# A change to a kernel

A Trainium2 kernel in raw Bass. Each change is traced through the code before it is run; then its result is given, and at the end why.

## The inputs

From the reference program:

~~~python
D_MODEL = 1024
BATCH = 1
SEQ = 512
DEPTH = 2
ATT_WIDTH = D_MODEL // 2
ATT_DIM = 64
ATT_HEADS = ATT_WIDTH // ATT_DIM
ATT_KV_HEADS = 2
KV_WIDTH = ATT_KV_HEADS * ATT_DIM
ROPE_DIM = ATT_DIM // 4
ROPE_THETA = 500000.0
CMP_BLOCK = 32
CMP_STRIDE = 16
SEL_BLOCK = 64
SEL_TOPK = 16
WINDOW = 512
Q_BLOCK = 128
FORCE_BONUS = 1.0e4
M_WIDTH = D_MODEL - ATT_WIDTH
M_HEADS = 4
M_DIM = M_WIDTH // M_HEADS
M_CHUNK = 64
M_CONV = 4
D_FF = ((8 * D_MODEL // 3 + 127) // 128) * 128
FFN_CONV = 3
RMS_EPS = 1e-6
IN_SIZES = (ATT_WIDTH, KV_WIDTH, KV_WIDTH, KV_WIDTH, KV_WIDTH, KV_WIDTH, KV_WIDTH,
            3 * ATT_HEADS, 2 * M_WIDTH, M_WIDTH, 2 * M_HEADS, M_WIDTH)
IN_COLS = sum(IN_SIZES)
kernel_name = 'hybrid_nsa_mlstm_convffn_adaln'
_drawn_inputs = setup_inputs
def setup_inputs(seed: int = 0) -> dict:
    key = jax.random.key(seed)
    ks = jax.random.split(key, 24)
    n = jax.random.normal
    L_ = DEPTH
    x = n(ks[0], (BATCH, SEQ, D_MODEL), jnp.float32)
    c = n(ks[1], (BATCH, D_MODEL), jnp.float32)
    offset = jax.random.randint(ks[2], (BATCH, 1), 0, 4096, dtype=jnp.int32)
    positions = offset + jnp.arange(SEQ, dtype=jnp.int32)[None, :]
    f_bias = jnp.linspace(3.0, 6.0, M_HEADS, dtype=jnp.float32)[None, :] + 0.1 * n(ks[3], (L_, M_HEADS))
    i_bias = 0.1 * n(ks[4], (L_, M_HEADS))
    return {
        'x': x,
        'c': c,
        'positions': positions,
        'norm1_g': 1.0 + 0.05 * n(ks[5], (L_, D_MODEL)),
        'norm2_g': 1.0 + 0.05 * n(ks[6], (L_, D_MODEL)),
        'ada_w': n(ks[7], (L_, D_MODEL, 6 * D_MODEL)) * (0.5 * D_MODEL ** -0.5),
        'ada_b': 0.02 * n(ks[8], (L_, 6 * D_MODEL)),
        'w_in': n(ks[9], (L_, D_MODEL, IN_COLS)) * D_MODEL ** -0.5,
        'cmp_pos': 0.1 * n(ks[10], (L_, 2, CMP_BLOCK, ATT_DIM)),
        'cmp_w1': n(ks[11], (L_, 2, CMP_BLOCK * ATT_DIM, ATT_DIM)) * (CMP_BLOCK * ATT_DIM) ** -0.5,
        'cmp_w2': n(ks[12], (L_, 2, ATT_DIM, ATT_DIM)) * ATT_DIM ** -0.5,
        'att_norm_g': 1.0 + 0.05 * n(ks[13], (L_, ATT_WIDTH)),
        'm_conv_w': n(ks[14], (L_, M_CONV, 2 * M_WIDTH)) * M_CONV ** -0.5,
        'm_conv_b': 0.02 * n(ks[15], (L_, 2 * M_WIDTH)),
        'm_gate_b': jnp.concatenate([i_bias, f_bias], axis=-1),
        'm_norm_g': 1.0 + 0.05 * n(ks[16], (L_, M_WIDTH)),
        'w_out': n(ks[17], (L_, D_MODEL, D_MODEL)) * D_MODEL ** -0.5,
        'ffn_up': n(ks[18], (L_, D_MODEL, 2 * D_FF)) * D_MODEL ** -0.5,
        'ffn_conv_w': n(ks[19], (L_, FFN_CONV, D_FF)) * FFN_CONV ** -0.5,
        'ffn_conv_b': 0.02 * n(ks[20], (L_, D_FF)),
        'ffn_down': n(ks[21], (L_, D_FF, D_MODEL)) * D_FF ** -0.5,
        'final_g': 1.0 + 0.05 * n(ks[22], (D_MODEL,)),
    }
def setup_inputs(seed=0):
    import zlib
    import numpy as np
    out = dict(_drawn_inputs(seed))
    spreads = {}
    factors = {'norm2_g': 2.8, 'att_norm_g': 3.295, 'm_conv_b': 8.0, 'm_norm_g': 3.756, 'ffn_conv_b': 8.0}
    for name, (base, spread) in spreads.items():
        noise = np.random.default_rng([zlib.crc32(name.encode()), seed]).standard_normal(out[name].shape)
        drawn = base * np.exp(spread * noise) if base else spread * noise
        out[name] = __import__('jax').numpy.asarray(drawn.astype(out[name].dtype))
    for name, factor in factors.items():
        out[name] = (out[name] * factor).astype(out[name].dtype)
    return out
~~~

## The kernel

This version passes the check below. Parts that the changes do not touch are left out, as marked.

~~~python
from contextlib import ExitStack
import numpy as np
import concourse.bass as bass
from concourse import mybir
dt = mybir.dt
F32, F32R, BF16 = dt.float32, dt.float32r, dt.bfloat16
ALU = mybir.AluOpType
ACT = mybir.ActivationFunctionType
AX = mybir.AxisListType
P = 128
D = 1024
T = 512
L = 2
KD = D // P
TT = T // P
F = 2816
KF = F // P
NH, DH, NG = 8, 64, 2
R = NH // NG
MH, MD = 4, 128
MC, FC = 4, 3
HALF = 8
CB, CS = 32, 16
# ... lines 24 to 33 left out
PARS = [("ada_b", 48), ("norm1_g", KD), ("norm2_g", KD), ("m_conv_w", 4 * KD), ("cmp_pos", CB),
        ("ffn_conv_b", KF), ("m_conv_b", KD), ("ffn_conv_w", 3 * KF), ("att_norm_g", KD // 2),
# ... lines 36 to 38 left out
U_QKV, U_MV, U_MO, U_MQK, U_OUT, U_UP, U_DOWN, UNITS = 0, 6, 8, 10, 14, 18, 40, 52
SLOT = 2048
RAW, HI = 3, 2
AUNITS = 24
ARING = 4
EARLY = 8
DOWN_K = [(0, 8), (8, 15), (15, 22)]
BODY = 6
LOOPED = KF // BODY * BODY
CREDIT = 2
PB = 5
NJ = 16
J_K, J_X = 8, 12
T_BANK = (4, 5, 7, 6)
# ... lines 53 to 58 stand in the diff
          att_norm_g, m_conv_w, m_conv_b, m_gate_b, m_norm_g, w_out, ffn_up, ffn_conv_w,
          ffn_conv_b, ffn_down, final_g, out):
    ctx = ExitStack()
    with ctx:
        cursor = [16512]
        def place(name, shape, dtype=F32, at=None):
            size = int(np.prod(shape[1:])) * (2 if dtype == BF16 else 4)
            if at is None:
                at = cursor[0]
                cursor[0] += (size + 31) // 32 * 32
            return nc.alloc_sbuf_tensor_at(name, shape, dtype, offset=at)
        xT = place("xT", [P, KD, T])
# ... lines 71 to 73 left out
        w_raw = place("w_raw", [P, RAW, SLOT])
        w_lo = place("w_lo", [P, RAW, SLOT], F32R, at=raw_at)
        w_hi = place("w_hi", [P, HI, SLOT], F32R)
# ... lines 77 to 79 left out
        asum = place("asum", [P, 2, T], at=hm_at)
# ... lines 81 to 85 left out
        ones = place("ones", [P, P])
        eps = place("eps", [P, 1])
        par_all = place("par_all", [P, 4, P])
        par = place("par", [P, NPAR])
        cact = place("cact", [P, KD])
# ... lines 91 to 95 left out
        gate_b = place("gate_b", [MH, L, 2])
        ada_at = cursor[0]
        a_raw = place("a_raw", [P, 2, SLOT])
        union = cursor[0]
        hid_hi = place("hid_hi", [P, KF, T], F32R)
        hid_lo = place("hid_lo", [P, KF, T], F32R)
# ... lines 102 to 105 left out
            def place(self, name, shape, dtype=F32):
                size = (int(np.prod(shape[1:])) * 4 + 31) // 32 * 32
                t = place(name, shape, dtype, at=self.at)
                self.at += size
                assert self.at <= self.stop, (name, self.at - self.stop)
                return t
        mix = Region(union, end)
        tok_at = mix.at
        tok = mix.place("tok", [P, NJ, TT, P])
        qk = place("qk", [P, NJ, T], F32R, at=tok_at)
        mw = place("mw", [P, 3, T], at=tok_at)
        mws = place("mws", [P, 2, W_ALL], at=tok_at + 3 * T * 4)
        v_sw = mix.place("v_sw", [P, TT, 2, NG, DH + 1])
        v_m = mix.place("v_m", [P, TT, MH, MD + 1])
        mixt_at = mix.at
        mixt = mix.place("mixt", [P, TT, D])
        a_mix = place("a_mix", [P, 2, SLOT], at=mixt_at)
        a_slot = [a_raw[:, 0, :], a_raw[:, 1, :], a_mix[:, 0, :], a_mix[:, 1, :]]
        mqk_at = mix.at
        mqk = mix.place("mqk", [P, 2 * MH, T])
        xab = place("xab", [P, 4, 2, CS // 2 * NCP], at=mqk_at)
        w1 = place("w1", [P, 2, CB // 2, DH], at=mqk_at + 8192)
        arow = mix.place("arow", [MH, T])
        late = mix.at
        pt = mix.place("pt", [P, 2, 2, T])
# ... lines 131 to 136 stand in the diff
        pos_i = place("pos_i", [P, TT], dt.int32, at=late + 4096)
        ang = place("ang", [P, TT, HALF], at=late + 4096 + 64)
        angn = place("angn", [P, TT, HALF], at=late + 4096 + 64 + 128)
        posf = place("posf", [P, TT], at=late + 4096 + 64 + 256)
        invf = place("invf", [P, HALF], at=late + 4096 + 64 + 288)
        over = place("over", [P, TT, HALF], at=late + 4096 + 64 + 320)
        att = Region(ada_at, union)
        ib, fb, fe, brow = (att.place(n, [MH, T]) for n in ("ib", "fb", "fe", "brow"))
# ... lines 145 to 162 left out
        ssq2 = att.place("ssq2", [P, TT, NH + MH])
        sqj = att.place("sqj", [P, MD])
        ffn = Region(ada_at, union)
        fy = ffn.place("fy", [P, 2, T])
        ft = ffn.place("ft", [P, 2, T])
        psum = ctx.enter_context(nc.psum_tensor("psum", [P, 8, T], F32))
        bank = [psum[:, i, :] for i in range(8)]
        def sem(name):
# ... lines 171 to 176 stand in the diff
        s_const, s_ang, s_sin = sem("s_const"), sem("s_ang"), sem("s_sin")
        s_prT, s_pall, s_cact, s_xT = sem("s_prT"), sem("s_pall"), sem("s_cact"), sem("s_xT")
        s_hi, s_lo, s_used = sem("s_hi"), sem("s_lo"), sem("s_used")
        s_aused, s_mod = sem("s_aused"), sem("s_mod")
        s_sqa, s_sql, s_ss, s_rt = sem("s_sqa"), sem("s_sql"), sem("s_ss"), sem("s_rt")
        s_hm, s_hhi, s_hlo = sem("s_hm"), sem("s_hhi"), sem("s_hlo")
        s_proj = sem("s_proj")
        s_qev, s_pev, s_mvev, s_moev = (sem(n) for n in ("s_qev", "s_pev", "s_mvev", "s_moev"))
        s_vone = sem("s_vone")
        s_cv1, s_cv2, s_cv3 = sem("s_cv1"), sem("s_cv2"), sem("s_cv3")
        s_rope = sem("s_rope")
        s_ift, s_ib, s_ln, s_rows, s_col, s_acol = (sem(n) for n in
                                                    ("s_ift", "s_ib", "s_ln", "s_rows", "s_col", "s_acol"))
        s_tp, s_thi, s_tev = sem("s_tp"), sem("s_thi"), sem("s_tev")
        s_hid, s_hids, s_cmp, s_cmpev = sem("s_hid"), sem("s_hids"), sem("s_cmp"), sem("s_cmpev")
        s_cS, s_csub, s_cexp, s_cT, s_cTev, s_cO, s_cev = (sem(n) for n in (
            "s_cS", "s_csub", "s_cexp", "s_cT", "s_cTev", "s_cO", "s_cev"))
        s_gat = sem("s_gat")
        s_S, s_nm, s_ST, s_exp, s_PV = (sem(n) for n in ("s_S", "s_nm", "s_ST", "s_exp", "s_PV"))
        s_nr, s_nrow = sem("s_nr"), sem("s_nrow")
        s_gated, s_comb, s_asq = sem("s_gated"), sem("s_comb"), sem("s_asq")
        s_mS, s_mW, s_mWS = sem("s_mS"), sem("s_mW"), sem("s_mWS")
        s_mO, s_mev = sem("s_mO"), sem("s_mev")
        s_rt2, s_rh, s_mixa, s_mixm = sem("s_rt2"), sem("s_rh"), sem("s_mixa"), sem("s_mixm")
        s_mT, s_mhi, s_mlo = sem("s_mT"), sem("s_mhi"), sem("s_mlo")
        s_xu = sem("s_xu")
        s_y1, s_y2, s_z, s_fv, s_fhi, s_flo = (sem(n) for n in (
            "s_y1", "s_y2", "s_z", "s_fv", "s_fhi", "s_flo"))
        s_fin, s_yT, s_yev = sem("s_fin"), sem("s_yT"), sem("s_yev")
# ... lines 206 to 214 left out
        def unit_used(eng, l, u):
            eng.wait_ge(s_used, l * UNITS + (u + 1 + CREDIT))
# ... lines 217 to 233 left out
        loads, where, tile_rows = [], {}, []
        for i, tile in enumerate(tiles):
            row = 0
            for name, src in tile:
                loads.append((i, row, src))
                where[name] = i * P + row
                row += src.shape[0]
            assert row <= P
            tile_rows.append(row)
        CROW, FROW = where["c"], where["final_g"]
        step_of = {name: n for name, n in PARS}
        step_of["ffn_conv_w"] = where["ffn_conv_w1"] - where["ffn_conv_w"]
        @block.sync
        def _(sp):
            for t in range(TT):
# ... lines 249 to 254 stand in the diff
                    sp.dma_start(dst, src).then_inc(s_w[u % RAW], 16)
            def slot(u, k, n):
                return w_raw[:, u % RAW, 0:k * n].rearrange("p (k n) -> p k n", k=k)
            def load_rows(l, u, w, col, n):
                half = (u % 2) * 4
                src = w.rearrange("l (k p) n -> l p k n", p=P)
                for i in range(2):
                    yield (slot(u, 4, n)[:, 2 * i:2 * i + 2, :],
                           src[l, :, half + 2 * i:half + 2 * i + 2, col:col + n])
            def load_cols(l, u, w, col, k0, k1):
                src = w.rearrange("l (k p) n -> l p k n", p=P)
# ... lines 266 to 277 stand in the diff
                elif u < 6:
                    half = (u % 2) * 4
                    src = w_in.rearrange("l (k p) n -> l p k n", p=P)
                    dst = slot(u, 4, 288)
                    load(l, u, [(dst[:, :, 0:280], src[l, :, half:half + 4, 1024:1304]),
                                (dst[:, :, 280:288], src[l, :, half:half + 4, C_IF:C_IF + 8])])
                elif u < U_MQK:
                    load(l, u, load_rows(l, u, w_in, C_MV if u < U_MO else C_MO, 512))
                else:
                    load(l, u, load_cols(l, u, w_in, C_MQK + (u - U_MQK) * 256, 0, KD))
            def load_up(l, u, j):
                src = ffn_up.rearrange("l (k p) n -> l p k n", p=P)
                dst = w_raw[:, u % RAW, :].rearrange("p (k n) -> p k n", k=KD)
# ... lines 291 to 308 stand in the diff
                for u in range(RAW, U_OUT):
                    load_w_in(l, u)
# ... lines 311 to 317 stand in the diff
                with sp.Fori(0, LOOPED // BODY) as i:
                    for s in range(BODY):
                        u = U_UP + s
                        sp.wait_ge(s_used, l * UNITS + i * BODY + (slot_need(u) + CREDIT))
                        src = ffn_up.rearrange("l (k p) n -> l p k n", p=P)
                        dst = w_raw[:, u % RAW, :].rearrange("p (k n) -> p k n", k=KD)
                        for side in range(2):
                            sp.dma_start(dst[:, :, side * P:(side + 1) * P],
                                         src[l, :, :, bass.ds(i * (BODY * P) + (s * P + side * F), P)])\
# ... lines 327 to 334 stand in the diff
                sp.dma_start(out[0].rearrange("(t p) n -> p t n", p=P)[:, :, c8 * P:(c8 + 1) * P],
                             otok[:, :, c8 * P:(c8 + 1) * P]).then_inc(s_out, 16)
            sp.wait_ge(s_out, 16 * KD)
        @block.gpsimd
        def _(pool):
            g = nc.gpsimd
            g.memset(ident[:], 0.0)
            g.memset(identb[:], 0.0)
            g.memset(tri[:], 0.0)
            g.memset(triT[:], 0.0)
            g.memset(ones[:], 1.0)
# ... lines 346 to 358 left out
            pool.drain().then_inc(s_flo, CREDIT)
            def low(l, u, i=0):
                pool.wait_ge(s_hi, l * UNITS + i * BODY + (u + 1))
                g.tensor_tensor(w_lo[:, u % RAW, :], w_raw[:, u % RAW, :],
                                w_hi[:, u % HI, :].bitcast(F32), ALU.subtract).then_inc(s_lo, 1)
            def low_part(l, u, n):
                pool.wait_ge(s_hi, l * UNITS + u + 1)
                g.tensor_tensor(w_lo[:, u % RAW, 0:n], w_raw[:, u % RAW, 0:n],
                                w_hi[:, u % HI, 0:n].bitcast(F32), ALU.subtract).then_inc(s_lo, 1)
            def square(first, norm, c8):
                pool.wait_ge(s_xu, first + c8 + 1)
                if c8 == 0:
                    pool.wait_ge(s_ss, norm)
                    g.tensor_tensor(hm[:, 2, :], xT[:, 0, :], xT[:, 0, :], ALU.mult)
                else:
                    g.tensor_tensor(rstd[:], xT[:, c8, :], xT[:, c8, :], ALU.mult)
# ... lines 375 to 382 left out
            with pool.Fori(0, L) as l:
                low(l, 0)
                pool.wait_ge(s_ss, 2 * l + 1)
# ... lines 386 to 418 left out
                def hidden_low(l, f, i, idx):
                    pool.wait_ge(s_fhi, l * KF + i * BODY + (f + 1))
# ... lines 421 to 423 left out
                with pool.Fori(0, LOOPED // BODY) as i:
# ... lines 425 to 427 left out
                for f in range(LOOPED, KF):
# ... lines 429 to 434 left out
                    hidden_low(l, f, 0, f)
                for q in range(4):
                    for d in range(3 * q + 2, min(3 * q + 5, UNITS - U_DOWN)):
                        k0, k1 = DOWN_K[d % 3]
                        low_part(l, U_DOWN + d, (k1 - k0) * 256)
                    for c8 in (2 * q, 2 * q + 1):
                        if c8 < KD - 2:
                            square(2 * KD + 2 * KD * l, 2 * l + 2, c8)
# ... lines 443 to 455 stand in the diff
                    s.activation(sin[:, :, i, :], ang[:], ACT.Sin)
                act.wait_ge(s_ang, 2)
                for i in range(2):
                    last = s.activation(cos[:, :, i, :], angn[:], ACT.Sin)
# ... lines 460 to 468 stand in the diff
            def high(l, u, i=0, n=SLOT):
                r = u % RAW
                before = u // RAW
                per = (UNITS + RAW - 1 - r) // RAW
                act.wait_ge(s_w[r], l * (32 * per) + i * (32 * BODY // RAW) + 32 * (before + 1))
                act.wait_ge(s_used, l * UNITS + i * BODY + (u - 1 + CREDIT))
                s.activation(w_hi[:, u % HI, 0:n], w_raw[:, r, 0:n], ACT.Copy).then_inc(s_hi, 1)
            def width(u):
# ... lines 477 to 479 left out
                    k0, k1 = DOWN_K[(u - U_DOWN) % 3]
                    return (k1 - k0) * 256
                return SLOT
            def norm_root(norm):
                act.wait_ge(s_ss, norm + 1)
                s.activation(rstd[:], bank[7], ACT.Sqrt, bias=eps[:, 0:1], scale=1.0 / D).then_inc(s_rt, 1)
            def norm_high(chunks, shift):
                for c8 in range(KD):
# ... lines 488 to 500 stand in the diff
                def conv_silu(c8):
                    act.wait_ge(s_cv2, l * 2 * MH + c8 + 1)
                    s.activation(mqk[:, c8, :], mqk[:, c8, :], ACT.Silu).then_inc(s_cv3, 1)
                def high_of(j, scale):
                    act.wait_ge(s_tp, l * NJ + (j - J_K + 4 if j >= J_K else j + 8) + 1)
                    b = T_BANK[(j - J_K + 4 if j >= J_K else j + 8) % 4]
                    s.activation(qk[:, j, :], bank[b], ACT.Copy, scale=scale).then_inc(s_thi, 1)
                for u in range(U_OUT):
# ... lines 509 to 513 left out
                    if u == U_MQK + 3:
                        act.wait_ge(s_col, l + 1)
                        cols = bank[6][:, 0:2 * TT * MH].rearrange("p (i t h) -> p i t h", i=2, t=TT)
                        s.activation(acol[:, 0], cols[:, 0], ACT.Copy)
                        s.activation(acol[:, 1], cols[:, 1], ACT.Exp, scale=-1.0).then_inc(s_acol, 1)
                    high(l, u + 2, n=width(u + 2))
                    if u == 1:
                        for t in range(TT):
                            projected(act, l, 0, t)
                            s.activation(tok[:, 0:NH, t, :].rearrange("p h (s d) -> p h s d", s=2),
                                         bank[t].rearrange("p (h s d) -> p h s d", h=NH, s=1)
                                         .broadcast_to([P, NH, 2, DH]), ACT.Copy).then_inc(s_qev, 1)
# ... lines 526 to 533 left out
                    if u == U_MQK:
                        act.wait_ge(s_hid, l + 1)
                        hid_ps = bank[4][0:DH, 0:4 * NCP].rearrange("p (i g n) -> p i g n", i=2, g=NG)
                        s.activation(hidk[:, :, 0:NC], hid_ps[:, 0, :, 0:NC], ACT.Silu)
                        for gr in range(NG):
                            last = s.activation(hidv[:, gr, :, 0:NC],
                                                hid_ps[:, 1, gr:gr + 1, 0:NC].broadcast_to([DH, 4, NC]), ACT.Silu)
                        last.then_inc(s_hids, 1)
                    if u == U_MQK + 1:
# ... lines 543 to 547 left out
                        s.activation(fe[:], fe[:], ACT.Ln, bias=ones[0:MH, 0:1]).then_inc(s_ln, 1)
# ... lines 549 to 553 left out
                def max_rows(g):
                    act.wait_ge(s_nr, l * 2 + g + 1)
                    s.activation(nrow[:, g, :], bank[6][0:8, :], ACT.Copy).then_inc(s_nrow, 1)
# ... lines 557 to 587 left out
                for c8 in range(KD):
                    act.wait_ge(s_mT, l * KD + c8 + 1)
                    s.activation(h_hi[:, c8, :], bank[c8 % 4], ACT.Copy,
# ... lines 591 to 593 left out
                last_squares(KD + 2 * KD * l, 2 * l + 1)
                norm_root(2 * l + 1)
                high(l, 19)
                norm_high(2 * KD * l + KD, 24)
                def hidden_step(l, f, i, idx):
                    unit_used(act, l, i * BODY + (U_UP + f))
                    a_ps = pair(f % 3)[0]
                    s.activation(fy[:, f % 2, :], a_ps, ACT.Identity,
                                 bias=par[:, bass.ds(idx + FB, 1)],
                                 scale=par[:, bass.ds(idx + FW + 2 * KF, 1)]).then_inc(s_y1, 1)
                    act.wait_ge(s_y2, l * KF + i * BODY + (f + 1))
                    s.activation(fy[:, f % 2, :], fy[:, f % 2, :], ACT.Silu).then_inc(s_z, 1)
                    act.wait_ge(s_fv, l * KF + i * BODY + (f + 1 + CREDIT))
                    s.activation(hid_hi[:, bass.ds(idx, 1), :], ft[:, f % 2:f % 2 + 1, :], ACT.Copy)\
                        .then_inc(s_fhi, 1)
                with act.Fori(0, LOOPED // BODY) as i:
                    for f in range(BODY):
                        high(l, U_UP + 2 + f, i)
                        hidden_step(l, f, i, i * BODY + f)
                for f in range(LOOPED, KF):
                    high(l, U_UP + 2 + f, n=width(U_UP + 2 + f))
# ... lines 615 to 621 stand in the diff
                s.activation(otok[:, :, c8 * P:(c8 + 1) * P],
                             bank[c8 % 4].rearrange("p (t n) -> p t n", t=TT), ACT.Copy).then_inc(s_yev, 1)
        @block.vector
        def _(dve):
            v = nc.vector
            PI = 3.1415925
            C1, C2 = 6.28125, 0.0019350051879882812
            C3 = float(2 * np.pi - C1 - C2)
# ... lines 630 to 636 stand in the diff
            v.tensor_tensor(ang[:], posf[:].unsqueeze(2).broadcast_to([P, TT, HALF]),
                            invf[:].unsqueeze(1).broadcast_to([P, TT, HALF]), ALU.mult)
            dve.drain()
            MAGIC = 12582912.0
            v.tensor_scalar(angn[:], ang[:], float(1 / (2 * np.pi)), MAGIC, ALU.mult, ALU.add)
            dve.drain()
            v.tensor_scalar(angn[:], angn[:], MAGIC, None, ALU.subtract)
            for step in (C1, C2, C3):
# ... lines 645 to 649 left out
            dve.drain().then_inc(s_ang, 1)
            v.tensor_scalar(over[:], angn[:], PI, -float(2 * np.pi), ALU.is_gt, ALU.mult)
            dve.drain()
            v.tensor_tensor(angn[:], angn[:], over[:], ALU.add)
            dve.drain()
            v.tensor_scalar(angn[:], angn[:], PI, -PI, ALU.min, ALU.max)
            dve.drain().then_inc(s_ang, 1)
            dve.wait_ge(s_prT, 1)
# ... lines 658 to 667 stand in the diff
                dve.drain()
                shift = (0, 24)[which]
                for c8 in range(KD + 1):
                    if c8 < KD:
                        if c8 >= 3:
                            dve.wait_ge(s_hlo, chunks + c8 - 2)
                        v.scalar_tensor_tensor(out=hm[:, c8 % 3, :], in0=xT[:, c8, :],
                                               scalar=am[:, which, c8:c8 + 1], in1=rstd[:],
                                               op0=ALU.mult, op1=ALU.mult).then_inc(s_hm, 1)
                    if c8 >= 1:
                        b = c8 - 1
                        dve.wait_ge(s_hhi, chunks + b + 1)
                        v.scalar_tensor_tensor(out=h_lo[:, b, :], in0=hm[:, b % 3, :],
# ... lines 681 to 702 stand in the diff
                        last = v.scalar_tensor_tensor(out=dst, in0=cols[:, kk, :], scalar=cact[:, k:k + 1], in1=dst,
                                                      op0=ALU.mult, op1=ALU.add)
                    if kk == KD // 2 - 1:
                        last.then_inc(s_aused, 1)
                    if k < KD - 1:
# ... lines 708 to 714 stand in the diff
                for name, n in PARS:
# ... lines 716 to 723 stand in the diff
                v.scalar_tensor_tensor(out=am[:, 0, :], in0=mod[:, 8:16], scalar=1.0, in1=par[:, N1:N1 + KD],
                                       op0=ALU.add, op1=ALU.mult)
                dve.drain().then_inc(s_mod, 1)
                norm(l, 2 * l, 2 * KD * l, 0)
                def doubled(j, t, src):
                    return v.tensor_copy(tok[:, j:j + NG, t, :].rearrange("p g (s d) -> p g s d", s=2),
                                         src.rearrange("p (g s d) -> p g s d", g=NG, s=1)
                                         .broadcast_to([P, NG, 2, DH]))
                for j in range(EARLY, 16):
                    ada(l, j)
                for i in range(TT, 3 * TT):
                    group, t = i // TT, i % TT
                    if i == 2 * TT:
                        for j in range(16, 20):
                            ada(l, j)
# ... lines 739 to 767 left out
                for j in range(20, AUNITS):
                    ada(l, j)
# ... lines 770 to 773 left out
                dve.wait_ge(s_ag, l * (AUNITS // 2) + AUNITS // 2)
# ... lines 775 to 790 left out
                for n in range(4):
                    dve.wait_ge(s_tp, l * NJ + n + 1)
                    for half in range(2):
                        p0, p1 = half * DH, (half + 1) * DH
                        src = bank[T_BANK[n]][p0:p1, :].rearrange("p (n c s) -> p n c s", s=2, c=CS // 2)
                        for ab in range(2):
                            col = CP + n // 2 * CS + ab * (CS // 2)
                            last = v.tensor_tensor(
                                xab[p0:p1, n, ab, :].rearrange("p (n c) -> p n c", c=CS // 2), src[:, :, :, half],
# ... lines 800 to 847 left out
                one = ones[0:MH, 0:1].broadcast_to([MH, T])
# ... lines 849 to 960 left out
                x_update(l, 16)
                norm(l, 2 * l + 1, 2 * KD * l + KD, 1)
                def hidden_step(l, f, i, idx):
                    a_ps, v_ps = pair(f % 3)
                    y = fy[:, f % 2, :]
                    dve.wait_ge(s_y1, l * KF + i * BODY + (f + 1))
                    v.scalar_tensor_tensor(out=y[:, 1:T], in0=a_ps[:, 0:T - 1],
                                           scalar=par[:, bass.ds(idx + FW + KF, 1)], in1=y[:, 1:T],
                                           op0=ALU.mult, op1=ALU.add)
                    dve.drain()
                    v.scalar_tensor_tensor(out=y[:, 2:T], in0=a_ps[:, 0:T - 2],
                                           scalar=par[:, bass.ds(idx + FW, 1)], in1=y[:, 2:T],
                                           op0=ALU.mult, op1=ALU.add).then_inc(s_y2, 1)
                    dve.wait_ge(s_z, l * KF + i * BODY + (f + 1))
                    dve.wait_ge(s_flo, l * KF + i * BODY + (f - 1 + CREDIT))
                    v.tensor_tensor(ft[:, f % 2, :], v_ps, y, ALU.mult).then_inc(s_fv, 1)
                with dve.Fori(0, LOOPED // BODY) as i:
                    for f in range(BODY):
# ... lines 979 to 985 stand in the diff
            for c8 in range(KD):
                if c8 >= 3:
                    dve.wait_ge(s_yT, c8 - 2)
                v.scalar_tensor_tensor(out=hm[:, c8 % 3, :], in0=xT[:, c8, :],
                                       scalar=par_all[:, FROW // P, FROW % P + c8:FROW % P + c8 + 1], in1=rstd[:],
                                       op0=ALU.mult, op1=ALU.mult).then_inc(s_fin, 1)
        @block.tensor
        def _(pe):
            m = nc.tensor.matmul
            pe.drain().then_inc(s_used, CREDIT)
            pe.wait_ge(s_const, 1)
            pe.wait_ge(s_par, 16 * len(loads))
            for i in range(4):
                n = tile_rows[i]
                last = nc.tensor.transpose(bank[7][:, i * P:i * P + n], prow[0:n, i, :], ident[0:n, 0:n])
            last.then_inc(s_prT, 1)
            pe.wait_ge(s_x, 16 * TT)
            for c8 in range(KD):
                if c8 >= 6:
                    pe.wait_ge(s_xu, c8 - 5)
                for t in range(TT):
# ... lines 1007 to 1016 stand in the diff
                pe.wait_ge(s_sqa, n + 1)
                m(bank[7], ones[:], hm[:, 2, :], start=True, stop=False)
                for i in range(2):
                    pe.wait_ge(s_sql, 2 * n + 1 + i)
                    last = m(bank[7], ones[:], hm[:, i, :], start=False, stop=(i == 1))
                last.then_inc(s_ss, 1)
            def three(ps, l_hi, l_lo, r_hi, r_lo, first, last):
                m(ps, l_hi, r_hi, start=first, stop=False)
# ... lines 1025 to 1038 left out
            def token_unit(l, u, n, between=None):
                group = u // 2
                pe.wait_ge(s_lo, l * UNITS + u + 1)
                for kk in range(4):
# ... lines 1043 to 1055 left out
                    if kk == 3:
                        last.then_inc(s_used, 1)
                    if between is not None:
                        between(kk)
            def column_unit(u, banks, nk, rhs, first, last, ready=None, between=None):
                for kk in range(nk):
                    if ready is not None:
                        ready(kk)
                    for e in range(2):
                        at = kk * 256 + e * P
                        hi, lo = rhs(kk)
                        ins = three(banks[e], w_hi[:, u % HI, at:at + P], w_lo[:, u % RAW, at:at + P], hi, lo,
                                    first and kk == 0, last and kk == nk - 1)
                    if kk == nk - 1:
                        ins.then_inc(s_used, 1)
                    if between is not None:
# ... lines 1072 to 1081 stand in the diff
                    def between(kk):
                        if (u, kk) in ada_at_step:
                            ada_sums(l, ada_at_step[u, kk])
                    return between
                for u in range(U_MV):
                    token_unit(l, u, 512 if u < 4 else 288, beside_ada(u))
                def transpose_chunk(n):
                    j = (J_X + n, J_K + n - 4, n - 8, n - 8)[n // 4]
# ... lines 1090 to 1216 left out
                for i in range(4):
                    u = U_MQK + i
                    pe.wait_ge(s_lo, l * UNITS + u + 1)
# ... lines 1220 to 1311 left out
                for q in range(4):
                    u = U_OUT + q
                    pe.wait_ge(s_lo, l * UNITS + u + 1)
                    if q == 3:
                        pe.wait_ge(s_xu, KD + 2 * KD * l + 2)
# ... lines 1317 to 1319 left out
                sum_squares(2 * l + 1)
                def up(l, f, i):
                    pe.wait_ge(s_lo, l * UNITS + i * BODY + (U_UP + f + 1))
                    pe.wait_ge(s_fv, l * KF + i * BODY + (f - 2 + CREDIT))
                    for kk in range(KD):
                        if f == 0:
                            pe.wait_ge(s_hlo, l * 2 * KD + KD + kk + 1)
                        for e in range(2):
                            at = kk * 256 + e * P
                            last = three(pair(f % 3)[e], w_hi[:, f % HI, at:at + P], w_lo[:, f % RAW, at:at + P],
                                         h_hi[:, kk, :], h_lo[:, kk, :], kk == 0, kk == KD - 1)
                    last.then_inc(s_used, 1)
                with pe.Fori(0, LOOPED // BODY) as i:
                    for f in range(BODY):
# ... lines 1334 to 1340 stand in the diff
                    if d % 3 == 0:
                        if q < 3:
                            pe.wait_ge(s_fv, l * KF + 20 + q + CREDIT)
                        else:
                            pe.wait_ge(s_xu, 2 * KD + 2 * KD * l + 2)
                    def made(kk):
                        pe.wait_ge(s_flo, l * KF + k0 + kk + 1 + CREDIT)
# ... lines 1348 to 1354 stand in the diff
                    pe.wait_ge(s_yev, c8 - 3)
                for t in range(TT):
                    last = nc.tensor.transpose(bank[c8 % 4][:, t * P:(t + 1) * P],
                                               hm[:, c8 % 3, t * P:(t + 1) * P], ident[:])
                last.then_inc(s_yT, 1)
NAMES = ["x", "c", "positions", "norm1_g", "norm2_g", "ada_w", "ada_b", "w_in", "cmp_pos", "cmp_w1", "cmp_w2",
         "att_norm_g", "m_conv_w", "m_conv_b", "m_gate_b", "m_norm_g", "w_out", "ffn_up", "ffn_conv_w",
         "ffn_conv_b", "ffn_down", "final_g"]
# ... lines 1363 to 1375 left out
~~~

## The check

Each version is built for the chip and then run in the instruction-level simulator with its race detector on. The run must end, and the outputs must be finite and agree with the reference within bounds. A version can fail by a data race, a semaphore race, a deadlock, NaN or inf, wrong values, a read of memory that it has not written, or a refusal by the build. The simulator fills memory that was never written with NaN and refuses most reads of bytes that still belong to an earlier tile.

## Change 1, to the kernel above

~~~diff
--- before.py
+++ after.py
@@ -53,6 +53,7 @@
 NW = NH * TT
 W_OFF = [0, 512, 896, 1152]
 W_ALL = 1280
+NEXT_AT = {1: 4, 3: 5, 5: 6, 7: 7}
 def slot_need(u):
     return u - 2 if u >= RAW else (0, -2, -1)[u]
 def build(nc, x, c, positions, norm1_g, norm2_g, ada_w, ada_b, w_in, cmp_pos, cmp_w1, cmp_w2,
@@ -131,6 +132,10 @@
         rt = place("rt", [P, 2, 14, 2 * TT, HALF], at=late)
         pT = place("pT", [P, TT, 2, P], at=late)
         gif = mix.place("gif", [P, TT, NGATE + 2 * MH])
+        asum0 = place("asum0", [P, 2, T], at=mixt_at - 8256)
+        a_mqk = place("a_mqk", [P, 2, SLOT], at=mqk_at)
+        a_tok = place("a_tok", [P, 2, SLOT], at=tok_at + 16384)
+        a_early = a_slot + [a[:, i, :] for a in (a_mqk, a_tok) for i in range(2)]
         xtok = place("xtok", [P, TT, D], at=tok_at)
         otok = place("otok", [P, TT, D], at=mixt_at)
         prow = place("prow", [P, 4, P], at=late)
@@ -171,6 +176,7 @@
             return ctx.enter_context(nc.semaphore(name))
         s_w = [sem(f"s_w{i}") for i in range(RAW)]
         s_a = [sem(f"s_a{i}") for i in range(ARING)]
+        s_e = [sem(f"s_e{i}") for i in range(EARLY)]
         s_asum, s_ag = sem("s_asum"), sem("s_ag")
         s_cw = sem("s_cw")
         s_x, s_par, s_pos, s_out = sem("s_x"), sem("s_par"), sem("s_pos"), sem("s_out")
@@ -249,6 +255,11 @@
                 sp.dma_start(xtok[:, t, :], x[0, t * P:(t + 1) * P, :]).then_inc(s_x, 16)
             sp.dma_start(gate_b[:], m_gate_b.rearrange("l (t h) -> h l t", t=2),
                          allow_slow_non_contiguous=True).then_inc(s_pos, 16)
+            sp.wait_ge(s_par, 16 * len(loads))
+            for i in range(EARLY):
+                sp.dma_start(a_early[i].rearrange("p (k n) -> p k n", k=KD // 2),
+                             ada_w.rearrange("l (k p) n -> l p k n", p=P)
+                             [0, :, i % 2 * 4:i % 2 * 4 + 4, i // 2 * T:(i // 2 + 1) * T]).then_inc(s_e[i], 16)
             def load(l, u, parts):
                 sp.wait_ge(s_used, l * UNITS + slot_need(u) + CREDIT)
                 for dst, src in parts:
@@ -266,12 +277,17 @@
                 mid = (k1 - k0) // 2
                 for a, b in ((0, mid), (mid, k1 - k0)):
                     yield slot(u, k1 - k0, 256)[:, a:b, :], src[l, :, k0 + a:k0 + b, col:col + 256]
+            def ada_rows(l, j):
+                return ada_w.rearrange("l (k p) n -> l p k n", p=P)[
+                    l, :, j % 2 * 4:j % 2 * 4 + 4, j // 2 * T:(j // 2 + 1) * T]
             def load_ada(l, j):
-                sp.wait_ge(s_aused, l * AUNITS + max(j - ARING + 1, 0) + CREDIT)
-                sp.dma_start(a_slot[j % ARING].rearrange("p (k n) -> p k n", k=KD // 2),
-                             ada_w.rearrange("l (k p) n -> l p k n", p=P)
-                             [l, :, j % 2 * 4:j % 2 * 4 + 4, j // 2 * T:(j // 2 + 1) * T])\
+                sp.wait_ge(s_aused, l * AUNITS + max(j - ARING + 1, EARLY))
+                sp.dma_start(a_slot[j % ARING].rearrange("p (k n) -> p k n", k=KD // 2), ada_rows(l, j))\
                     .then_inc(s_a[j % ARING], 16)
+            def load_next(l, after, i):
+                sp.wait_ge(s_aused, l * AUNITS + (AUNITS + i))
+                sp.dma_start(a_slot[1].rearrange("p (k n) -> p k n", k=KD // 2), ada_rows(after, i))\
+                    .then_inc(s_e[i], 16)
             def load_w_in(l, u):
                 if u < 4:
                     load(l, u, load_rows(l, u, w_in, (u // 2) * 512, 512))
@@ -291,18 +307,11 @@
                 load(l, u, [(dst[:, :, 0:P], src[l, :, :, bass.ds(j * P, P)]),
                             (dst[:, :, P:2 * P], src[l, :, :, bass.ds(j * P + F, P)])])
             with sp.Fori(0, L) as l:
-                load_ada(l, 0)
-                load_ada(l, 1)
-                load_w_in(l, 0)
-                sp.wait_ge(s_used, l * UNITS + CREDIT)
-                for j in range(2, 6):
+                after = sp.snap(L - 1 - l)
+                for u in (1, 2, 0):
+                    load_w_in(l, u)
+                for j in range(EARLY, EARLY + 2):
                     load_ada(l, j)
-                load_w_in(l, 1)
-                load_ada(l, 6)
-                load_ada(l, 7)
-                load_w_in(l, 2)
-                load_ada(l, 8)
-                load_ada(l, 9)
                 for i in range(2):
                     sp.dma_start(w1[:, i, :, :], cmp_w1.rearrange("l i (c p) j -> l p i c j", p=P)[l, :, i])\
                         .then_inc(s_cw, 16)
@@ -311,7 +320,7 @@
                     for j in {3: range(10, 14), 4: range(14, 18), 5: (18, 19), 6: (20, 21), 8: (22, 23)}.get(u, ()):
                         load_ada(l, j)
                     if u == 11:
-                        sp.wait_ge(s_aused, l * AUNITS + AUNITS + CREDIT)
+                        sp.wait_ge(s_aused, l * AUNITS + AUNITS)
                         sp.dma_start(w2[:], cmp_w2.rearrange("l i j d -> l j i d")[l]).then_inc(s_cw, 16)
                 for u in range(U_OUT, U_UP):
                     load(l, u, load_cols(l, u, w_out, (u - U_OUT) * 256, 0, KD))
@@ -327,8 +336,11 @@
                                 .then_inc(s_w[u % RAW], 16)
                 for j in range(LOOPED, KF):
                     load_up(l, U_UP + j, j)
+                    load_next(l, after, j - LOOPED)
                 for d in range(UNITS - U_DOWN):
                     u = U_DOWN + d
+                    if d in NEXT_AT:
+                        load_next(l, after, NEXT_AT[d])
                     load(l, u, load_cols(l, u, ffn_down, (d // 3) * 256, *DOWN_K[d % 3]))
             for c8 in range(KD):
                 sp.wait_ge(s_yev, c8 + 1)
@@ -443,13 +455,10 @@
         @block.scalar
         def _(act):
             s = nc.scalar
+            act.dma_start(pos_i[:], positions[0].rearrange("(t p) -> p t", p=P),
+                          allow_slow_non_contiguous=True).then_inc(s_pos, 16)
             for i, row, src in sorted(loads, key=lambda x: -x[0]):
                 act.dma_start(prow[row:row + src.shape[0], i, :], src).then_inc(s_par, 16)
-            act.dma_start(pos_i[:], positions[0].rearrange("(t p) -> p t", p=P),
-                          allow_slow_non_contiguous=True).then_inc(s_pos, 16)
-            act.wait_ge(s_pall, 1)
-            s.activation(cact[:], par_all[:].rearrange("p a b -> p (a b)")[:, CROW:CROW + KD], ACT.Silu)\
-                .then_inc(s_cact, 1)
             def rope_tables():
                 act.wait_ge(s_ang, 1)
                 for i in range(2):
@@ -460,9 +469,11 @@
                 last.then_inc(s_sin, 1)
                 act.wait_ge(s_const, 1)
                 s.activation(identr[:], ident[0:8, :], ACT.Copy)
-            def last_squares(first, norm):
+            def last_squares(first, norm, late=None):
                 for i in range(2):
                     act.wait_ge(s_xu, first + KD - 1 + i)
+                    if late is not None and i == 0:
+                        act.wait_ge(s_ag, late)
                     if i == 0:
                         act.wait_ge(s_ss, norm)
                     s.activation(hm[:, i, :], xT[:, KD - 2 + i, :], ACT.Square).then_inc(s_sql, 1)
@@ -488,13 +499,19 @@
                     act.wait_ge(s_hm, chunks + c8 + 1)
                     s.activation(h_hi[:, c8, :], hm[:, c8 % 3, :], ACT.Identity,
                                  bias=mod[:, shift + c8:shift + c8 + 1]).then_inc(s_hhi, 1)
+            rope_tables()
+            act.wait_ge(s_pall, 1)
+            s.activation(cact[:], par_all[:].rearrange("p a b -> p (a b)")[:, CROW:CROW + KD], ACT.Silu)\
+                .then_inc(s_cact, 1)
+            for c8 in range(KD):
+                act.wait_ge(s_xT, c8 + 1)
+                s.activation(xT[:, c8, :], bank[c8 % 6], ACT.Copy).then_inc(s_xu, 1)
             last_squares(0, 0)
-            rope_tables()
             with act.Fori(0, L) as l:
+                norm_root(2 * l)
                 high(l, 0)
+                norm_high(2 * KD * l, 0)
                 high(l, 1)
-                norm_root(2 * l)
-                norm_high(2 * KD * l, 0)
                 def conv_first(c8):
                     s.activation(mqk[:, c8, :], bank[c8 % 4], ACT.Identity, bias=par[:, MB + c8:MB + c8 + 1],
                                  scale=par[:, MW + 3 * KD + c8:MW + 3 * KD + c8 + 1]).then_inc(s_cv1, 1)
@@ -615,7 +632,7 @@
                     hidden_step(l, f, 0, f)
                 for u in range(U_DOWN + 2, UNITS):
                     high(l, u, n=width(u))
-                last_squares(2 * KD + 2 * KD * l, 2 * l + 2)
+                last_squares(2 * KD + 2 * KD * l, 2 * l + 2, l * (AUNITS // 2) + (AUNITS + EARLY) // 2)
             norm_root(2 * L)
             for c8 in range(KD):
                 act.wait_ge(s_yT, c8 + 1)
@@ -630,7 +647,6 @@
             inv = (np.float32(500000.0) ** (-np.arange(0, 2 * HALF, 2, dtype=np.float32) / np.float32(2 * HALF)))
             for i in range(HALF):
                 v.memset(invf[:, i:i + 1], float(inv[i]))
-            dve.drain().then_inc(s_aused, CREDIT)
             dve.wait_ge(s_pos, 32)
             v.tensor_copy(posf[:], pos_i[:])
             dve.drain().then_inc(s_fv, CREDIT)
@@ -658,10 +674,6 @@
             for i in range(4):
                 last = v.tensor_copy(par_all[:, i, 0:tile_rows[i]], bank[7][:, i * P:i * P + tile_rows[i]])
             last.then_inc(s_pall, 1)
-            for c8 in range(KD):
-                dve.wait_ge(s_xT, c8 + 1)
-                v.tensor_copy(xT[:, c8, :], bank[c8 % 6]).then_inc(s_xu, 1)
-            dve.drain()
             def norm(l, n, chunks, which):
                 dve.wait_ge(s_rt, n + 1)
                 v.reciprocal(rstd[:], rstd[:])
@@ -681,22 +693,21 @@
                                                scalar=mod[:, shift + b:shift + b + 1],
                                                in1=h_hi[:, b, :].bitcast(F32),
                                                op0=ALU.add, op1=ALU.subtract).then_inc(s_hlo, 1)
-            def x_update(l, gate):
+            def x_update(l, gate, ada=None):
                 for q in range(4):
+                    for i in (4, 5) if q == 0 else (5 + q,) if q < 3 else ():
+                        if ada is not None:
+                            ada(l, AUNITS + i)
                     unit_used(dve, l, U_OUT + q if gate == 16 else U_DOWN + 3 * q + 2)
                     for e in range(2):
                         c8 = 2 * q + e
                         ps = (pair((q + 2) % 3) if gate == 16 else pair((q + 1) % 3))[e]
                         v.scalar_tensor_tensor(out=xT[:, c8, :], in0=ps, scalar=mod[:, gate + c8:gate + c8 + 1],
                                                in1=xT[:, c8, :], op0=ALU.mult, op1=ALU.add).then_inc(s_xu, 1)
-            def ada(l, j):
-                g, cols = j // 2, a_slot[j % ARING].rearrange("p (k n) -> p k n", k=KD // 2)
-                if j % 2 == 0:
-                    dve.drain()
-                    dve.wait_ge(*((s_ag, l * (AUNITS // 2) + g - 1) if g >= 2 else (s_ss, 2 * l + 1)))
-                dve.wait_ge(s_a[j % ARING], l * (16 * AUNITS // ARING) + 16 * (j // ARING + 1))
+            def multiply(j, src, sums):
+                cols, dst = src.rearrange("p (k n) -> p k n", k=KD // 2), sums[:, j // 2 % 2, :]
                 for kk in range(KD // 2):
-                    k, dst = j % 2 * (KD // 2) + kk, asum[:, g % 2, :]
+                    k = j % 2 * (KD // 2) + kk
                     if k == 0:
                         last = v.tensor_scalar(dst, cols[:, kk, :], cact[:, k:k + 1], None, ALU.mult)
                     else:
@@ -708,7 +719,22 @@
                         dve.drain()
                     else:
                         dve.drain().then_inc(s_asum, 1)
+            def ada(l, j):
+                if j % 2 == 0:
+                    dve.drain()
+                    dve.wait_ge(s_ag, l * (AUNITS // 2) + j // 2 - 1)
+                if j < AUNITS:
+                    dve.wait_ge(s_a[j % ARING], l * (16 * (AUNITS - EARLY) // ARING) + 16 * ((j - EARLY) // ARING + 1))
+                    multiply(j, a_slot[j % ARING], asum)
+                else:
+                    dve.wait_ge(s_e[j - AUNITS], 16 * l + 32)
+                    multiply(j, a_slot[1], asum)
             dve.wait_ge(s_cact, 1)
+            for j in range(EARLY):
+                if j % 2 == 0 and j >= 4:
+                    dve.wait_ge(s_ag, j // 2 - 1)
+                dve.wait_ge(s_e[j], 16)
+                multiply(j, a_early[j], asum0)
             with dve.Fori(0, L) as l:
                 flat = par_all[:].rearrange("p a b -> p (a b)")
                 at = 0
@@ -716,8 +742,6 @@
                     v.tensor_copy(par[:, at:at + n], flat[:, bass.ds(l * step_of[name] + where[name], n)])
                     at += n
                 dve.drain()
-                for j in range(EARLY):
-                    ada(l, j)
                 dve.wait_ge(s_ag, l * (AUNITS // 2) + EARLY // 2)
                 v.tensor_tensor(mod[:, 0:16], bank[6][:, 0:16], par[:, AB:AB + 16], ALU.add)
                 dve.drain()
@@ -979,7 +1003,8 @@
                         hidden_step(l, f, i, i * BODY + f)
                 for f in range(LOOPED, KF):
                     hidden_step(l, f, 0, f)
-                x_update(l, 40)
+                    ada(l, AUNITS + f - LOOPED)
+                x_update(l, 40, ada)
             dve.wait_ge(s_rt, 2 * L + 1)
             v.reciprocal(rstd[:], rstd[:])
             dve.drain()
@@ -1007,10 +1032,11 @@
                     last = nc.tensor.transpose(bank[c8 % 6][:, t * P:(t + 1) * P],
                                                xtok[:, t, c8 * P:(c8 + 1) * P], ident[:])
                 last.then_inc(s_xT, 1)
-            def ada_sums(l, g):
+            def ada_sums(l, g, src=asum):
                 pe.wait_ge(s_asum, l * (AUNITS // 2) + g + 1)
                 for i in range(4):
-                    last = m(bank[6][:, 4 * g + i:4 * g + i + 1], asum[:, g % 2, i * P:(i + 1) * P], ones[:, 0:1],
+                    at = 4 * (g % (AUNITS // 2)) + i
+                    last = m(bank[6][:, at:at + 1], src[:, g % 2, i * P:(i + 1) * P], ones[:, 0:1],
                              start=True, stop=True)
                 last.then_inc(s_ag, 1)
             def sum_squares(n):
@@ -1072,10 +1098,10 @@
                         between(kk)
             def h_of(k):
                 return h_hi[:, k, :], h_lo[:, k, :]
+            sum_squares(0)
+            for g in range(EARLY // 2):
+                ada_sums(0, g, asum0)
             with pe.Fori(0, L) as l:
-                sum_squares(2 * l)
-                for g in range(EARLY // 2):
-                    ada_sums(l, g)
                 ada_at_step = {(1, 3): 4, (2, 1): 5, (2, 3): 6, (3, 1): 7, (5, 1): 8, (5, 3): 9, (7, 1): 10,
                                (7, 3): 11}
                 def beside_ada(u):
@@ -1334,7 +1360,11 @@
                         up(l, f, i)
                 for f in range(LOOPED, KF):
                     up(l, f, 0)
+                    if f == LOOPED + 2:
+                        ada_sums(l, AUNITS // 2)
                 for d in range(UNITS - U_DOWN):
+                    if d in (1, 5, 8):
+                        ada_sums(l, AUNITS // 2 + {1: 1, 5: 2, 8: 3}[d])
                     u, q = U_DOWN + d, d // 3
                     k0, k1 = DOWN_K[d % 3]
                     pe.wait_ge(s_lo, l * UNITS + u + 1)
@@ -1348,7 +1378,7 @@
                     column_unit(u, pair((q + 1) % 3), k1 - k0,
                                 lambda kk: (hid_hi[:, k0 + kk, :], hid_lo[:, k0 + kk, :]),
                                 d % 3 == 0, d % 3 == 2, made if q == 0 else None)
-            sum_squares(2 * L)
+                sum_squares(2 * l + 2)
             for c8 in range(KD):
                 pe.wait_ge(s_fin, c8 + 1)
                 if c8 >= 4:
~~~

### Trace

1. Hunks in order.
 - `NEXT_AT = {1: 4, 3: 5, 5: 6, 7: 7}` places next-layer ada loads among the down units.
 - New buffers: `asum0` at `mixt_at - 8256`, `a_mqk`, `a_tok`, and the list `a_early`. New semaphores `s_e[0..7]`.
 - SP: eight early ada DMAs; `load_ada` waits without CREDIT; new `load_next` into `a_slot[1]`; weight loads reordered to 1, 2, 0; `after = sp.snap(L - 1 - l)`; `load_next` after each tail `load_up` and before down units 1, 3, 5, 7.
 - ACT: position DMA first, `rope_tables` earlier, `xT` copies moved here from DVE, `norm_root` before `high(l, 0)`, and a `late` wait on `s_ag` in `last_squares`.
 - DVE: initial `s_aused` credit removed; `multiply` split out of `ada`; early eight in a prologue; `ada(l, 24..27)` in the tail of the hidden steps; `ada(l, 28..31)` in `x_update`.
 - PE: `ada_sums` takes a source and wraps at 12 groups; first sums before the loop; groups 12 to 15 in the FFN; `sum_squares(2 * l + 2)` moved inside the loop.

2. Placement of the new buffers. `tok` is 16*4*128*4 = 32768 bytes and `xtok` takes its first 16384. `a_tok` takes bytes 16384 to 32768, so it misses `xtok`. `mqk` is 8*512*4 = 16384 bytes, exactly `a_mqk`. `w1` sits in the upper half of `a_mqk`; its DMA follows `load_ada(l, 8)`, which waits `s_aused` >= 8, so all early reads are over. `prow` is at `late`, beyond `mqk` and `arow`. These placements close.

3. `asum0`. `v_m` is 4*4*129*4 = 8256 bytes, so `asum0` covers its first 4096 bytes, including several of the columns at index `MD`. Could a fill of those columns meet the early sums? Pool waits `s_ss` at `2 * l + 1`, while PE issues `ada_sums(0, g, asum0)` after `sum_squares(0)`, so `s_ss` does not order the reads of `asum0`. The writer of those columns, with `s_vone`, stands in left-out lines. This stays open and cannot carry the verdict.

4. Moved `xT` copies. Bank 7 holds the parameter transposes, which DVE copies out before `s_pall`. ACT now waits `s_pall` before its `xT` copies, and `s_xu` comes from those copies. The squares wait for `s_xu` and PE waits `s_sqa` before writing bank 7, so the old order is kept through ACT. `last_squares(0, 0)` waits `s_xu` >= 7 for chunk 6 and >= 8 for chunk 7, matching the copies. DVE produces `s_ang` before it waits on `s_prT`, so `rope_tables` ahead of the copies makes no cycle.

5. Weight order 1, 2, 0. `slot_need` gives -2, -1, 0, so in layer 1 the waits are `s_used` >= 52, 53, 54 with the credit of 2. Units 49, 50, 51 occupy slots 1, 2, 0 and finish at exactly those counts. This closes.

6. Ada counts. `s_aused` rises once per `multiply`, at `kk == KD // 2 - 1`. The prologue gives 8; `j` = 8..23 gives 16 more, total 24; the next eight give 32 = 24 + 8 at the start of layer 1. `load_ada(l, 10)` waits max(7, 8) = 8 and `load_ada(l, 12)` waits 9, so slot 0 is free after unit 8. `s_a` counts 4 uses per slot per layer, 16*16/4 = 64, which matches the wait. `s_e[i]` is 16 after the early load and 32 after the layer 0 `load_next`, matching `16 * l + 32`.

7. `asum` and bank 6 in the FFN. `asum` shares `hm`. ACT's final squares wait `s_ag` >= 12*l + 16, and the sums give 4 + 8 + 4 = 16 in layer 0. Columns wrap: g = 12 writes columns 0 to 3. DVE waits `s_ag` >= 12*l + 4 in the next layer, 16 for l = 1. These close.

8. `a_slot[1]` in the FFN. `fy` and `ft` together take 8192 bytes from `ada_at`, exactly `a_slot[0]`; slot 1 begins after them. There is no overlap with FFN data.

9. The single slot is a ring of one, so each `load_next` must wait for the previous unit's multiply. Does that wait fit between the weight loads? `LOOPED` = 22 // 6 * 6 = 18. The SP tail is `load_up(l, U_UP + j, j)` then `load_next(l, after, j - LOOPED)`:
 - unit 36, next 0, waiting `s_aused` >= 24 in layer 0
 - unit 37, next 1, waiting `s_aused` >= 25
 - unit 38, next 2, waiting 26
 - unit 39, next 3, waiting 27

 Next 0 passes, since 24 is reached before the FFN. Next 1 needs the multiply of `ada(l, 24)`.

10. Who gives count 25? In the DVE tail, `hidden_step(l, f, 0, f)` comes first and then `ada(l, AUNITS + f - LOOPED)`. For f = 18 DVE first waits `dve.wait_ge(s_y1, l * KF + i * BODY + (f + 1))`, which is `s_y1` >= 19. Only ACT's hidden step 18 gives that increment.

11. ACT's tail for f = 18 begins with `high(l, U_UP + 2 + f, n=width(U_UP + 2 + f))`, i.e. unit 38, before `hidden_step(l, f, 0, f)`. In `high`, u = 38 gives r = 2 and before = 12, so ACT waits `s_w[2]` >= 32*13 = 416. Slot 2 carries units 2, 5, ..., 38, which are 13 units at 32 each. The count of 416 thus requires both DMAs of unit 38. `load_next` increments `s_e`, not `s_w`, so it cannot fill the count.

12. Could unit 38 have been issued before next 1? The looped part of SP ends at unit 35, and the tail issues 36, 37, then next 1, then 38. An SP wait blocks all later DMA issues on that sequencer; the Trainium skill states that semaphore waits of a DMA happen on the issuing sequencer before dispatch. Unit 38 therefore stays behind `s_aused` >= 25.

13. The cycle in layer 0: SP holds unit 38 until DVE multiplies unit 24. DVE holds that until `s_y1` = 19. ACT holds hidden step 18 until unit 38 has landed. No credit enters it: `s_aused` no longer starts with CREDIT, and `s_y1` carries none here. Each engine runs its stream in program order, so no schedule avoids it.

14. Remaining places, briefly. `after` is 1 for l = 0 and 0 for l = 1, so its index stays in range; the last layer's preload is only surplus work. The `NEXT_AT` entries lie past the cycle and are never reached.

15. Weighing. The cycle of steps 9 to 13 is certain on every schedule and rests on printed lines alone. The `asum0` question of step 3 would be met earlier if a left-out fill touched those bytes, but nothing printed shows it. The forecast is a deadlock in the layer 0 FFN tail, with SP waiting on `s_aused`, DVE on `s_y1` and ACT on `s_w[2]`.

Verdict before the run: it deadlocks (chance of passing: 4 in 100).

### Result

The version deadlocked.

~~~text
DeadlockException: Deadlock detected!
simulate(): machine quiescent with 7 timeline(s) still parked — deadlock:
  Core 0: ACT waits for SP, SP waits for DVE, DVE waits for ACT.
  The program has branches, so an instruction said to be still to come may never run.
  Core 0: ACT is stuck at I-2397 (RegisterAlu, just before kernel.py:486): s_w2 (Sem102) is 384 and must be >= 416. SP I-174 (DMACopy, kernel.py:266) adds 16 on each pass of its loop, and SP is stuck in that loop at I-7699; 25 more instructions would add to it.
  Core 0: SP is stuck at I-7699 (FusedRegOps, just before kernel.py:289): s_aused (Sem132) is 24 and must be >= 25. DVE I-2833 (TensorScalarPtr, kernel.py:714) adds 1 on each pass of its loop, and DVE is stuck in that loop at I-3846; 23 more instructions would add to it.
  Core 0: DVE is stuck at I-3846 (TensorScalarPtr, kernel.py:991): s_y1 (Sem195) is 18 and must be >= 19. ACT I-2175 (Activation, kernel.py:618) adds 1 on each pass of its loop, and ACT is stuck in that loop at I-2397; 9 more instructions would add to it.
  Core 0: PL is stuck at I-1339 (TensorTensor, kernel.py:374): s_hi (Sem129) is 38 and must be >= 39. ACT I-1523 (Activation, kernel.py:486) adds 1 on each pass of its loop, and ACT is stuck in that loop at I-2397; 39 more instructions would add to it.
  Core 0: PE is stuck at I-6789 (RegisterAlu, just before kernel.py:1050): s_lo (Sem130) is 38 and must be >= 39. PL I-1006 (TensorTensor, kernel.py:374) adds 1 on each pass of its loop, and PL is stuck in that loop at I-1339; 39 more instructions would add to it.
~~~

## Trying a fix

Steps 9 to 13 found this: SP waits for `s_aused` 25 (is 24), DVE for `s_y1` 19 (is 18), ACT for `s_w2` 416 (is 384). Preload i must follow unit 37 + i. `NEXT_AT` repeats the slip: preload 4 precedes unit 41, which ACT needs first.

~~~diff
--- before.py
+++ after.py
@@ -54,5 +54,5 @@
 W_OFF = [0, 512, 896, 1152]
 W_ALL = 1280
-NEXT_AT = {1: 4, 3: 5, 5: 6, 7: 7}
+NEXT_AT = {1: 3, 2: 4, 3: 5, 5: 6, 7: 7}
 def slot_need(u):
     return u - 2 if u >= RAW else (0, -2, -1)[u]
@@ -337,5 +337,6 @@
                 for j in range(LOOPED, KF):
                     load_up(l, U_UP + j, j)
-                    load_next(l, after, j - LOOPED)
+                    if j > LOOPED:
+                        load_next(l, after, j - LOOPED - 1)
                 for d in range(UNITS - U_DOWN):
                     u = U_DOWN + d
~~~

Preloads 0 to 4 now follow units 37, 38, 39, 40 and 41, so ACT can run the hidden step that each preload's wait needs. Preloads 5 to 7 wait only for work on units already issued, and `s_aused` and `s_e` keep their totals. PE's waits before down units 1, 5 and 8 also close. The left-out Pool lines, the uses of bank 6 and all of layer 1 remain the risk, since the first run never reached them. Chance of passing: 84 in 100.

The patched version passed the check.

The run confirms that the new positions end the cycle, the repeated slip at preload 4 included; neither hunk was tested alone, and no chip ran it. All eight preloads stay, each of 0 to 4 one unit later. "Preload i must follow unit 37 + i" holds for 1 to 4 only; preload 0 could stay after unit 36. "the first run never reached them" is false of bank 6 and Pool, both at work in layer 0.

## Why change 1 failed

The deciding rule comes from the code, and the message confirms it: SP issues in program order, so a blocked wait there holds every later load. The Trainium skill's DMA page also places semaphore waits on the issuing sequencer before dispatch, so a chip would hang too (not run). Before the change the FFN stream of SP waited on `s_used` alone, so a DVE count could hold a weight load only through the units that PE had to finish, which are earlier than the unit being loaded.

The trace in hindsight. The forecast was right. Steps 9 to 13 decided it, and their counts agree with the message. Step 14 left the `NEXT_AT` entries as never reached; once the tail is mended, the entry for preload 4 before unit 41 would have closed the same kind of cycle.

Step 3 left `asum0` against the columns of `v_m` open because the fill stands in left-out lines. The patched version keeps `asum0` unchanged and passed, so the simulator's race detector raised no objection there; that settles nothing about the chip.

To carry over. When a prefetch wait is inserted into an in-order load stream, find which engine gives its count and check whether that engine, or any engine that it waits for in turn, first needs a load queued behind the wait. Here DVE gives the count, and the need lies in ACT's lookahead, `high(l, U_UP + 2 + f)`.
